# Two transformer layers: gated linear attention with experts, then attention with retention

A Trainium2 kernel in Tile, and a series of changes to it. Each change is traced through the code, then its result is given.

The kernel runs a first layer with gated linear attention, pooling and 32 routed experts, then a second layer with attention, retention and gated feed-forward parts. Weights arrive by DMA into rotating slots; many are split into a high and a low part so that several matmuls make up one product. The expert loop runs eleven units: tokens are gathered by matmul for up to two units at a time, and each unit projects its own in and out in the four `psb` banks and scatters into four accumulators `y` held in `psa`. Tokens beyond an expert's `limit` of slots are handled by `beyond()`, a conditional block that adds to `xres`, which later enters `y` through identity matmuls. Dependencies come from tracked tile accesses, slots from the pools, and selected issue orders from `after` and `manual_schedule`.

## The inputs

The reference program's inputs, by name, type and shape:

~~~text
x: float32 [1, 256, 1024]
c: float32 [1, 1024]
ctx: float32 [1, 256, 1024]
c_ctx: float32 [1024]
w_ada: float32 [1, 1024, 6144]
b_ada: float32 [1, 6144]
norm1_g: float32 [1, 1024]
w_in: float32 [1, 1024, 2080]
w_decay: float32 [1, 2, 16, 256]
b_decay: float32 [1, 2, 256]
gla_norm_g: float32 [1, 128]
w_pool: float32 [1, 4, 128, 128]
pool_scale: float32 [1, 512]
w_out: float32 [1, 1024, 1024]
norm2_g: float32 [1, 1024]
w_router_group: float32 [1, 1024, 4]
w_router_expert: float32 [1, 1024, 32]
w_expert_in: float32 [1, 32, 1024, 512]
w_expert_out: float32 [1, 32, 256, 1024]
final_norm_g: float32 [1024]
p_2: float32 [1, 1, 256, 256]
positions_2: int32 [1, 256]
ffn1_norm_2: float32 [1, 1024]
ffn1_w_gate_2: float32 [1, 1024, 2816]
ffn1_w_up_2: float32 [1, 1024, 2816]
ffn1_w_down_2: float32 [1, 2816, 1024]
mix_norm_2: float32 [1, 1024]
w_in_2: float32 [1, 1024, 6344]
ret_gn_2: float32 [1, 1024]
w_branch_a_2: float32 [1, 512, 1024]
w_branch_b_2: float32 [1, 1024, 1024]
w_out_2: float32 [1, 1024, 1024]
ffn2_norm_2: float32 [1, 1024]
ffn2_w_gate_2: float32 [1, 1024, 2816]
ffn2_w_up_2: float32 [1, 1024, 2816]
ffn2_w_down_2: float32 [1, 2816, 1024]
ple_norm_2: float32 [1, 1024]
w_ple_gate_2: float32 [1, 1024, 1024]
w_ple_proj_2: float32 [1, 256, 1024]
final_norm_2: float32 [1024]
~~~

## The kernel

This version passes the check below. Parts that the changes do not touch are left out, as marked.

~~~python
from contextlib import ExitStack, contextmanager
import numpy as np
import concourse.bass as bass
import concourse.tile as tile
from concourse import mybir
from concourse._compat import with_exitstack
F32 = mybir.dt.float32
F32R = mybir.dt.float32r
I32 = mybir.dt.int32
BF16 = mybir.dt.bfloat16
AF = mybir.ActivationFunctionType
ALU = mybir.AluOpType
AX = mybir.AxisListType
PSUM = bass.MemoryType.PSUM
P = 128
D = 1024
KD = 8
NE = 32
NU = 11
CAP = 32
NEG = -1e30
GONE = -3e38
TWO_PI_A = 6.28125
TWO_PI_B = float(np.float32(2 * np.pi - 6.28125))
TWO_PI_C = float(2 * np.pi - 6.28125 - float(np.float32(2 * np.pi - 6.28125)))
PI_SAFE = 3.1415925
def shape_constants():
# ... lines 28 to 30 left out
    blocks = [
# ... lines 32 to 34 left out
        np.concatenate([k // 64 == m[:, 0:32], k // 64 == m[:, 0:32] - 2, np.tile(np.arange(1, 33)[None, :], (P, 1)),
# ... lines 36 to 71 left out
def body(ctx: ExitStack, tc: tile.TileContext, I, out, dbg=None):
    nc = tc.nc
    mm = nc.tensor.matmul
    V, S, G = nc.vector, nc.scalar, nc.gpsimd
    cp = ctx.enter_context(tc.tile_pool(name="cp", bufs=1))
    xp = ctx.enter_context(tc.tile_pool(name="xp", bufs=1))
    gp4 = ctx.enter_context(tc.tile_pool(name="gp4", bufs=11))
    gp2 = ctx.enter_context(tc.tile_pool(name="gp2", bufs=7))
    gp1 = ctx.enter_context(tc.tile_pool(name="gp1", bufs=6))
    sp = ctx.enter_context(tc.tile_pool(name="sp", bufs=2))
    psa = ctx.enter_context(tc.tile_pool(name="psa", bufs=4, space=PSUM))
    psb = ctx.enter_context(tc.tile_pool(name="psb", bufs=4, space=PSUM))
    ends = {"left": ctx.enter_context(ExitStack()), "right": ctx.enter_context(ExitStack())}
    kinds, turn_of = {}, {}
    SHAPES = {"g4": ([P, 1024], F32), "raw": ([P, 2048], F32), "hi": ([P, 1024], F32R), "lo": ([P, 1024], F32R), "mw": ([P, 3, 512], F32)}
    def weight_pools(side, *pools):
        ends[side].close()
        for kind in SHAPES:
            kinds[kind] = [x for x in kinds.get(kind, []) if x[0] != side]
            turn_of[kind] = 0
        for kind, bufs in pools:
            name = f"{kind}{side[0]}{sum(x[0] == side for x in kinds[kind])}"
            pool = ends[side].enter_context(tc.tile_pool(name=name, bufs=bufs, side=side, reuse_waits="tile"))
            kinds[kind] += [(side, pool)] * bufs
    def weight(kind, name=None, dt=None):
        of = kinds[kind]
        pool = of[turn_of[kind] % len(of)][1]
        turn_of[kind] += 1
        shape, dt0 = SHAPES[kind]
        return pool.tile(shape, dt or dt0, tag=kind, name=name or kind)
    def t4x(name, dt=F32):
        return weight("g4", name, dt)
    weight_pools("left", ("raw", 3), ("hi", 4), ("lo", 4), ("g4", 3))
    weight_pools("right", ("raw", 2), ("hi", 2), ("lo", 2))
    def acc():
        return psa.tile([P, 512], F32, tag="acc", name="acc")
    def bank():
        return psb.tile([P, 512], F32, tag="mm", name="mm")
    def small(n, name, bufs=2, dt=F32):
        return sp.tile([P, n], dt, tag=name, name=name, bufs=bufs)
    def t4(name, dt=F32):
        return gp4.tile([P, 1024], dt, tag="g4", name=name)
    def t2(name, dt=F32):
        return gp2.tile([P, 512], dt, tag="g2", name=name)
    def t1(name, dt=F32):
        return gp1.tile([P, 256], dt, tag="g1", name=name)
    def blocks(name, n, dt=F32, x=0):
        tiles = [(t4x if i < x else t4)(f"{name}{i}", dt).rearrange("p (a b) -> p a b", b=256) for i in range((n + 3) // 4)]
        return [tiles[k // 4][:, k % 4, :] for k in range(n)], tiles
    def blocks2(name, n, x=0):
        tiles = [(t4x if i < x else t4)(f"{name}{i}", F32R).rearrange("p (a i b) -> p a i b", a=2, i=2) for i in range(n // 2)]
        return [tiles[k // 2][:, k % 2] for k in range(n)]
    def show(name, ap):
        if dbg is not None and name in dbg:
            nc.sync.dma_start(dbg[name], ap)
    def v2(ap):
        return ap.rearrange("p (a b) -> p a b", a=2)
    def v4(ap):
        return ap.rearrange("p (a b) -> p a b", a=4)
    def load(src, a, b):
        t = weight("raw")
        v = t[:, : a * b].rearrange("p (a b) -> p a b", a=a)
        nc.sync.dma_start(v, src)
        return v
    behind = []
    @contextmanager
    def after(instructions):
        with ExitStack() as order:
            for i in instructions:
                order.enter_context(tc.issue_after(i.ins))
            yield
    def split(raw):
        a, b = raw.shape[1], raw.shape[2]
        hi = weight("hi")
        lo = weight("lo")
        h = hi[:, : a * b].rearrange("p (a b) -> p a b", a=a)
        l = lo[:, : a * b].rearrange("p (a b) -> p a b", a=a)
        with after(behind):
            split_act(h, l, raw)
        return h, l
    def kxn(w, k0, nk, c0, n):
        return load(w[k0 * P:(k0 + nk) * P, c0:c0 + n].rearrange("(k p) f -> p k f", p=P), nk, n)
    def split_act(hi, lo, src):
        S.copy(hi, src)
        return V.tensor_tensor(lo, src, hi.bitcast(F32), op=ALU.subtract)
    newton = []
    def rsqrt(ss, n, scale, eps, name, ss2=None):
        v, z, t = (small(n, name + x, 4) for x in "vzt")
        f1 = -float(np.cbrt(2.0 * scale ** 0.5))
        f0 = -((-f1 * 8.0 / 3.0) ** 0.2)
        if ss2 is not None:
            if eps:
                V.tensor_scalar(v, ss, ss2, eps / scale, op0=ALU.add, op1=ALU.add)
            else:
                V.tensor_tensor(v, ss, ss2, op=ALU.add)
        elif eps:
            V.tensor_scalar(v, ss, eps / scale, None, op0=ALU.add)
        else:
            v = ss
        bits = 0x5F3759DF - float(np.log2(-f0)) * 2.0 ** 23 - 2.0 ** 31
        V.tensor_scalar(z.bitcast(I32), v.bitcast(I32), -0.5, bits, op0=ALU.mult, op1=ALU.add)
        for f in (f0, f1):
            if n == 1:
                V.tensor_scalar(t, z, v, z, op0=ALU.mult, op1=ALU.mult)
            else:
                V.tensor_tensor(t, z, v, op=ALU.mult)
                V.tensor_tensor(t, t, z, op=ALU.mult)
            if f == f0:
                V.scalar_tensor_tensor(t, t, 10.0 / 3.0 / (f * f), t, op0=ALU.subtract, op1=ALU.mult)
                V.scalar_tensor_tensor(z, t, 5.0 / f ** 4, z, op0=ALU.add, op1=ALU.mult)
            else:
                newton[:] = [V.scalar_tensor_tensor(z, t, 3.0 / (f * f), z, op0=ALU.subtract, op1=ALU.mult)]
        return z
    def rms(xt):
        ss = small(2, "rmsss", 4)
        junk = gp2.tile([P, 1024], BF16, tag="g2", name="junk")
# ... lines 188 to 190 left out
        return rsqrt(ss[:, 0:1], 1, 1.0 / D, 1e-6, "rms", ss[:, 1:2])
    def row_bcast(dst, row, n):
        nc.sync.dma_start(dst, bass.AP(tensor=row.tensor, offset=row.offset, ap=[[0, P], [1, n]]))
        return dst
    cst = cp.tile([P, 4, P], F32, name="cst")
# ... lines 196 to 198 left out
    LF, LB, SF, SB, AFW = (tri[:, i * P:(i + 1) * P] for i in range(5))
# ... lines 200 to 207 left out
    xres = xp.tile([P, 2, D], F32, name="xres")
    xT2 = xp.tile([P, KD, 2, 256], F32R, name="xT2")
    xTh, xTl = xT2[:, :, 0, :], xT2[:, :, 1, :]
    cstr = cp.tile([P, 3, P], F32R, name="cstr")
    identr, onesr, strictr = (cstr[:, i, :] for i in range(3))
    CI = cp.tile([P, 2, 32], F32R, name="CI")
    vT = cp.tile([P, 44], F32, name="vT")
    sT = cp.tile([P, KD, 32], F32, name="sT")
# ... lines 216 to 239 left out
    def tok_panel(lhs, w, c0, n, skip=(0, 0), between=None):
        pa = [(acc(), acc()) for _ in lhs]
        for kh in range(2):
            tok_mm(pa, lhs, w, c0, n, 0, KD - 1, kh, skip)
            if between:
                between()
        return pa
# ... lines 247 to 254 left out
    def halves(dst, pb):
        S.copy(dst, pb[:, 256:512])
        V.tensor_tensor(dst, dst, pb[:, 0:256], op=ALU.add)
    def down(w, nk, hh, hl, order=None, between=None):
        pa = [[acc() for _ in range(2)] for _ in range(2)]
        order = order or list(range(0, nk, 2))
        seq = [k + kk for k in order for kk in range(2)]
        def step(k, t, hi, lo, ns=(0, 1)):
            c = slice(t * P, (t + 1) * P)
            for n in ns:
                mm(pa[t][n], hh[k][:, c], hi[:, 0, n * 512:(n + 1) * 512], start=k == seq[0], stop=False)
            for n in ns:
                mm(pa[t][n], hl[k][:, c], hi[:, 0, n * 512:(n + 1) * 512], start=False, stop=False)
            for n in ns:
                mm(pa[t][n], hh[k][:, c], lo[:, 0, n * 512:(n + 1) * 512], start=False, stop=k == seq[-1])
        late = []
        for k0 in order:
            if between and k0 == order[len(order) // 2]:
                between()
            raw = kxn(w, k0, 2, 0, D)
            for kk in range(2):
                parts = split(raw[:, kk:kk + 1, :])
                step(k0 + kk, 0, *parts)
                if k0 + kk in seq[-4:]:
                    late.append((k0 + kk, parts))
                else:
                    step(k0 + kk, 1, *parts)
        for n in range(2):
            for k, parts in late:
                step(k, 1, *parts, ns=(n,))
        return pa
# ... lines 286 to 298 left out
    def ada_load(k, c0, nk, n):
        return kxn(I["w_ada"][0], k, nk, c0, n)
# ... lines 301 to 306 left out
    def ada_row(pa, w, k, nch):
        for j in range(nch):
            mm(pa[32 * j:32 * j + 32, :], sT[:, k, :], w[:, 512 * j:512 * j + 512], start=k == 0, stop=False)
# ... lines 310 to 321 left out
    def ada_step(part, j, k2):
        w = load(I["w_ada"][0, 2 * k2 * P:(2 * k2 + 2) * P, j * D:(j + 1) * D].rearrange("(k p) f -> p k f", p=P), 2, D)
        for kk in range(2):
            V.scalar_tensor_tensor(part, w[:, kk, :], sT[:, 2 * k2 + kk, 0:1], part, op0=ALU.mult, op1=ALU.add)
# ... lines 326 to 336 left out
    V.memset(wd, 0.0)
    def norm_T(src, name):
        xn = [t4("xn"), t4("xn")]
        dst, tiles = blocks(name, KD)
# ... lines 341 to 370 left out
    modT = cp.tile([P, 4, 4, 2], F32, name="modT")
    V.tensor_copy(modT, pt.rearrange("p (s j c) -> p j s c", s=4, c=32)[:, :, :, 0:2])
    modT = modT.rearrange("p j s v -> p (j s) v")
    gaT = cp.tile([P, KD, 2], F32, name="gaT")
# ... lines 375 to 390 left out
    def gate_load():
        return [kxn(I["w_ada"][0], 4 * (k2 % 2) + 2 * (k2 // 2), 2, 5 * D, D) for k2 in range(4)]
    grow = cp.tile([P, 512], F32, name="grow")
# ... lines 394 to 441 left out
    def sums(o, terms):
        n = 2 * len(terms)
        for i, (mask, x, c) in enumerate((m, x, c) for m, both, c in terms for x in both):
            mm(o, mask, x[:, c], start=i == 0, stop=i == n - 1)
# ... lines 446 to 470 left out
    F_, B_ = slice(0, 256), slice(256, 512)
# ... lines 472 to 493 left out
    dec = cp.tile([P, 2, 2, 4], F32, name="dec")
# ... lines 495 to 540 left out
    for t in range(2):
        for d, mask in ((0, LF), (1, LB)):
# ... lines 543 to 545 left out
            for h in range(4):
                r = slice((h % 2) * 64, (h % 2) * 64 + 64)
                o = (pe, po)[h % 2][:, (h // 2) * P:(h // 2 + 1) * P]
                mm(o, kbT[r, 2 * d + h // 2, t * P:(t + 1) * P], qbT[r, 2 * d + h // 2, t * P:(t + 1) * P],
                   start=True, stop=True)
            w4 = w.rearrange("p (a b) c -> p a b c", b=2)
            for b, pb in ((0, pe), (1, po)):
                V.copy_predicated(w4[:, :, b, :], mask[:, None, :].to_broadcast([P, 2, P]).bitcast(I32),
                                  v2(pb[:, 0:256]))
        V.tensor_tensor(sc[t][0], sc[t][0], sc[t][1], op=ALU.add)
    catT, catt = blocks("catT", KD)
    cah, caht = blocks("cah", KD, F32R)
    cal, calt = blocks("cal", KD, F32R)
    pp = tok_panel((xL,), w_in, 1568, 512, (0, 0), ada_some)
    p_ = v2(t4("p_"))
# ... lines 561 to 563 left out
    wp = v4(t2("wp"))
    nc.sync.dma_start(wp, I["w_pool"][0].rearrange("g c d -> c g d"))
    mT = v4(t4("mT"))
    for g2 in range(2):
# ... lines 568 to 574 left out
    for g in range(4):
        pb = bank()
        mm(pb[:, :256], wp[:, g, :], mT[:, g, :], start=True, stop=True)
        S.activation(catT[4 + g], pb[:, :256], AF.Copy, scale=pscT[:, g:g + 1])
    split_act(caht[1], calt[1], catt[1])
    ada_some(16)
    gta, shm, gm = wide[2], wide[3], wide[4]
    experts = [list(range(3 * u, min(3 * u + 3, NE))) for u in range(NU)]
    wi, wo = {}, {}
    def unit_load(src, e):
        t = weight("mw")
        nc.sync.dma_start(t[:, :len(e)], src.rearrange("e p f -> p e f"))
        return t
    def unit_loads(u, some=12):
        e = experts[u]
        a, b = e[0], e[-1] + 1
        for k in range(KD):
            if k < some and (u, k) not in wi:
                wi[u, k] = unit_load(I["w_expert_in"][0, a:b, k * P:(k + 1) * P, :], e)
        for n in range(2):
            for k in range(2):
                if 8 + 2 * n + k < some and (u, k, n) not in wo:
                    wo[u, k, n] = unit_load(I["w_expert_out"][0, a:b, k * P:(k + 1) * P, n * 512:(n + 1) * 512], e)
    wr = t2("wr")[:, :KD * 40].rearrange("p (k f) -> p k f", k=KD)
    G.memset(wr, 0.0)
    nc.sync.dma_start(wr[:, :, 0:4], I["w_router_group"][0].rearrange("(k p) f -> p k f", p=P))
    nc.sync.dma_start(wr[:, :, 8:40], I["w_router_expert"][0].rearrange("(k p) f -> p k f", p=P))
    shT, gmT, base = small(8, "shT", 1), small(8, "gmT", 1), small(40, "base", 1)
    def columns():
        pb = bank()
        for i, part in enumerate((shm, gm)):
            for n in range(2):
                j = 32 * (2 * i + n)
                mm(pb[j:j + 32, :], ones[:, 0:32], part[:, n * 512:(n + 1) * 512], start=True, stop=True)
        row = t2("modrow")
        S.copy(row, pb)
        pb = bank()
        for k in range(4):
            nc.tensor.transpose(pb[:, k * P:(k + 1) * P], row[:, k * P:(k + 1) * P], ident)
        cols = pb.rearrange("p (k j c) -> p c j k", j=4, c=32)
        V.tensor_copy(shT.rearrange("p (j k) -> p j k", j=2), cols[:, 0, 0:2])
        V.scalar_tensor_tensor(gmT.rearrange("p (j k) -> p j k", j=2), cols[:, 0, 2:4], 1.0,
                               g2T.rearrange("p (j k) -> p j k", j=2), op0=ALU.add, op1=ALU.mult)
        pb = bank()
        for k in range(2):
            for j in range(4):
                mm(pb[32 * j:32 * j + 32, 0:40], shT[:, 2 * j + k:2 * j + k + 1].to_broadcast([P, 32]), wr[:, 2 * j + k, :],
                   start=k == 0, stop=k == 1)
        row = small(40, "brow", 1)
        V.tensor_scalar(row, pb[:, 0:40], 1.0 / 32.0, None, op0=ALU.mult)
        mm(pb[:, 64:104], ones, row, start=True, stop=True)
        V.tensor_copy(base, pb[:, 64:104])
        V.memset(base[:, 4:8], GONE)
        V.tensor_tensor(wr, wr, gmT[:, :, None].to_broadcast([P, KD, 40]), op=ALU.mult)
        spread(gta)
    pe, po = bank(), bank()
    oo, orr = [], []
    for t in range(2):
        ss = small(4, "oss")
        junk = t1("ojunk")[:, :P]
        for h in range(4):
            c0 = 256 * t + (h // 2) * P
            o = (pe, po)[h % 2][:, c0:c0 + P]
            r = slice((h % 2) * 64, (h % 2) * 64 + 64)
            mm(o, sc[t][0][:, h, :], v_[:, t, h * P:(h + 1) * P], start=True, stop=False, skip_group_check=True)
            for d in range(2):
                for cc in range(2):
                    n = 2 * t + cc
                    mm(o[cc * 64:cc * 64 + 64, :], qbT[r, 2 * d + h // 2, n * 64:(n + 1) * 64],
                       stt[d][r, n, h // 2, :], start=False, stop=d == 1, skip_group_check=True)
            S.activation(junk, o, AF.Square, accum_out=ss[:, h:h + 1])
            oo.append(o)
        orr.append(rsqrt(ss, 4, 1.0 / P, 1e-6, "orm"))
    weight_pools("right", ("mw", 5))
    pg = tok_panel((xL,), w_in, 1024, 512, (0, 0), ada_some)
    unit_loads(0, 5)
    sg = v2(t4("sg"))
    glg = t1("glg")[:, :P]
    row_bcast(glg, I["gla_norm_g"][0], P)
    for t in range(2):
        S.activation(sg[:, t, :], pg[0][t], AF.Silu)
        V.tensor_tensor(v4(sg[:, t, :]), v4(sg[:, t, :]), glg[:, None, :].to_broadcast([P, 4, P]), op=ALU.mult)
        o_sb = v4(t2("osb"))
        pt = bank()
        for h in range(4):
            V.scalar_tensor_tensor(o_sb[:, h, :], oo[4 * t + h], orr[t][:, h:h + 1], sg[:, t, h * P:(h + 1) * P],
                                   op0=ALU.mult, op1=ALU.mult)
            nc.tensor.transpose(pt[:, h * P:(h + 1) * P], o_sb[:, h, :], ident)
        S.copy(catt[0][:, :, t * P:(t + 1) * P], v4(pt))
    split_act(caht[0], calt[0], catt[0])
    show("cat0", catt[0])
    show("cat1", catt[1])
    po = down(I["w_out"][0], KD, cah, cal, (4, 6, 0, 2), columns)
    lg40 = small(80, "lg", 1).rearrange("p (t f) -> p t f", t=2)
    lg4, lg = lg40[:, :, 0:8], lg40[:, :, 8:40]
    xr = xT2.rearrange("p k i c -> p (k i c)").rearrange("p (i t d) -> p i t d", i=2, t=2)
    xrh, xrl = xr[:, 0], xr[:, 1]
    rr, rr_last, x1T = [], [], []
    def x1_tile(t):
        om = t4("om")
        x1T.append(t4("x1T").rearrange("p (k c) -> p k c", c=P))
        pbs = [bank(), bank()]
        for n in range(2):
            c = slice(n * 512, (n + 1) * 512)
            V.tensor_tensor(om[:, c], po[t][n], gta[:, c], op=ALU.mult)
            V.tensor_tensor(xres[:, t, c], xres[:, t, c], om[:, c], op=ALU.add)
            for kk in range(4):
                k = 4 * n + kk
                nc.tensor.transpose(pbs[n][:, kk * P:(kk + 1) * P], xres[:, t, k * P:(k + 1) * P], ident)
            S.copy(x1T[t][:, 4 * n:4 * n + 4, :], v4(pbs[n]))
        rr.append(rms(xres[:, t, :]))
        rr_last.append(newton[-1])
    def logits(t):
        pl = bank()
        for k in range(KD):
            mm(pl[:, 0:40], x1T[t][:, k, :], wr[:, k, :], start=k == 0, stop=k == KD - 1)
        V.scalar_tensor_tensor(lg40[:, t, :], pl[:, 0:40], rr[t], base, op0=ALU.mult, op1=ALU.add)
    gtm = t4("gtm")
    with tc.high_priority():
        x1_tile(0)
        logits(0)
    x1_tile(1)
    logits(1)
    def gate_spread(row):
        for n in range(2):
            pb = bank()
            mm(pb, gsel[:, n:n + 1].to_broadcast([P, P]), row, start=True, stop=True)
            S.copy(gtm[:, n * 512:(n + 1) * 512], pb)
    gate_spread(grow)
    show("x1", xres)
    def gather_parts(t):
        S.activation(xrh[:, t, :], xres[:, t, :], AF.Copy, scale=rr[t])
        V.scalar_tensor_tensor(xrl[:, t, :], xres[:, t, :], rr[t], xrh[:, t, :].bitcast(F32), op0=ALU.mult,
                               op1=ALU.subtract)
    weight_pools("left", ("mw", 4), ("mw", 5), ("mw", 2))
    turn_of["mw"] = len(wi)
    for u in range(2):
        unit_loads(u)
    places, xgs = {}, {}
    def place(b):
        us = slice(2 * b, min(2 * b + 2, NU))
        nu = us.stop - us.start
        n = 4 * nu
        p4 = t2("p4", F32R).rearrange("p (t e s) -> p t e s", t=2, s=32)[:, :, 0:n]
        s4 = slot4.rearrange("p t u i -> p t (u i)")[:, :, 8 * b:8 * b + n]
        for t in ((0, 1) if b == 0 else (slice(0, 2),)):
            shape = [P, n, 32] if b == 0 else [P, 2, n, 32]
            V.tensor_tensor(p4[:, t], (iota[:, None, :] if b == 0 else iota[:, None, None, :]).to_broadcast(shape),
                            s4[:, t, :, None].to_broadcast(shape), op=ALU.is_equal)
        places[b] = p4.rearrange("p t e s -> p t (e s)")
        xgs[b] = []
    def tops(src, n, name, then, dt=F32):
        w = src.shape[2]
        m8 = small(16, name + "m").rearrange("p (t n) -> p t n", t=2)
        wn = small(2 * w, name + "w", 1).rearrange("p (t n) -> p t n", t=2)
# ... lines 730 to 732 left out
        for t in range(2):
            V.max(m8[:, t, :], src[:, t, :])
        V.tensor_copy(k8[:, :, 0:n], m8[:, :, 0:n])
        for t in range(2):
            V.match_replace(wn[:, t, :], k8[:, t, :], src[:, t, :], 2 * -GONE / 3)
        V.tensor_scalar(to, wn, 0.6 * -GONE, then[1], op0=then[0], op1=ALU.mult)
        return to, m8
# ... lines 740 to 771 left out
    V.tensor_scalar(slot4[:, :, :, 0], slot4[:, :, :, 0], -float(CAP), None, op0=ALU.add)
    placed = V.tensor_scalar(slot4[:, :, NU - 1, 3], slot4[:, :, NU - 1, 3], -float(CAP), None, op0=ALU.add)
    place(0)
    which = small(11, "which", 1)
# ... lines 776 to 778 left out
    V.tensor_reduce(ownsum, which, axis=AX.X, op=ALU.add)
    owners = small(1, "owners", 1, I32)
    V.tensor_copy(owners, ownsum)
    e4 = small(8, "e4").rearrange("p (t n) -> p t n", t=2)
    V.tensor_tensor(e4, lg4[:, :, 0:4], gm8[:, :, 0:1].to_broadcast([P, 2, 4]), op=ALU.subtract)
    S.activation(e4, e4, AF.Exp)
    gp = small(2, "gp")
    V.tensor_reduce(gp, e4, axis=AX.X, op=ALU.add)
    gate3 = cp.tile([P, 2, 33], F32, name="gate3")
    V.memset(gate3, 0.0)
    gates = gate3[:, :, 0:32]
    V.tensor_tensor(gates, lg, em8[:, :, 0:1].to_broadcast([P, 2, 32]), op=ALU.subtract)
    S.activation(gates, gates, AF.Exp)
    ws = small(2, "ws")
# ... lines 793 to 798 left out
    V.tensor_scalar(limit, own.rearrange("p u i -> p (u i)"), float(CAP), float(CAP), op0=ALU.mult, op1=ALU.add)
    V.tensor_tensor(many, many, limit, op=ALU.subtract)
    V.tensor_scalar(many, many, 0.0, None, op0=ALU.max)
    loads = small(32, "loads", 1, I32)
# ... lines 803 to 817 left out
    split_act(g3[:, :, :, 0], g3[:, :, :, 1], gate4.rearrange("p t u i -> p t (u i)"))
    def beyond():
        over = nc.values_load(mosti[0:1, 0:1], min_val=0, max_val=256)
        with tc.If(over > 0):
            go = small(64, "go", 1).rearrange("p (t f) -> p t f", t=2)
            V.tensor_tensor(go, slot[:, :, 0:32], limit[:, None, 0:32].to_broadcast([P, 2, 32]), op=ALU.is_gt)
            V.tensor_tensor(go, go, gates, op=ALU.mult)
            h2T, _ = blocks("h2T", KD)
            for k in range(KD):
                pb = bank()
                for t in range(2):
                    for i, src in enumerate((xrh, xrl)):
                        mm(pb[:, t * P:(t + 1) * P], src[:, t, k * P:(k + 1) * P], identr, start=i == 0, stop=i == 1)
                S.activation(h2T[k], pb[:, 0:256], AF.Identity, bias=shT[:, k:k + 1], scale=gmT[:, k:k + 1])
            with tc.For_i(0, NE, 1) as e:
                excess = nc.values_load(loads[0:1, bass.ds(e, 1)], min_val=0, max_val=256)
                with tc.If(excess > 0):
                    e_in, e_out = I["w_expert_in"][0, bass.ds(e, 1)][0], I["w_expert_out"][0, bass.ds(e, 1)][0]
                    pair_ = [bank(), bank()]
                    for c in range(2):
                        for m in range(2):
                            part = t4("part").rearrange("p (k f) -> p k f", k=KD)
                            c0 = 256 * c + P * m
                            nc.sync.dma_start(part, e_in[:, c0:c0 + P].rearrange("(k p) f -> p k f", p=P))
                            for k in range(KD):
                                mm(pair_[m][:, c * 256:(c + 1) * 256], part[:, k, :], h2T[k],
                                   start=k == 0, stop=k == KD - 1)
                    ho = v2(t2("ho"))
                    for m in range(2):
                        S.activation(ho[:, m, :], pair_[m][:, 0:256], AF.Silu)
                        V.tensor_tensor(ho[:, m, :], ho[:, m, :], pair_[m][:, 256:512], op=ALU.mult)
                    parts = [t4("part"), t4("part")]
                    for k in range(2):
                        nc.sync.dma_start(parts[k], e_out[k * P:(k + 1) * P, :])
                    for t in range(2):
                        for n in range(2):
                            pa = bank()
                            c = slice(n * 512, (n + 1) * 512)
                            for k in range(2):
                                mm(pa, ho[:, k, t * P:(t + 1) * P], parts[k][:, c], start=k == 0, stop=k == 1)
                            yo = t2("yo")
                            V.scalar_tensor_tensor(yo, pa, go[:, t, bass.ds(e, 1)], gtm[:, c], op0=ALU.mult, op1=ALU.mult)
                            V.tensor_tensor(xres[:, t, c], xres[:, t, c], yo, op=ALU.add)
    y = [(acc(), acc()), (acc(), acc())]
    def gather_mm(b, k2, pb, i, ts=(0, 1)):
        w = places[b].shape[2]
        for kk in range(2):
            k = 2 * k2 + kk
            for t in ts:
                mm(pb[:, kk * 256:kk * 256 + w], (xrh, xrl)[i][:, t, k * P:(k + 1) * P], places[b][:, t, :],
                   start=i == 0 and t == 0 and kk == 0, stop=i == 1 and t == 1, skip_group_check=True)
    def gather(b, k2, pb=None):
        if k2 % 2 == 0:
            xgs[b].append(v4(t4("xg")))
        g = xgs[b][-1][:, 2 * (k2 % 2):2 * (k2 % 2) + 2, :]
        if pb is None:
            pb = bank()
            gather_mm(b, k2, pb, 0)
        gather_mm(b, k2, pb, 1)
        w = places[b].shape[2]
        for kk in range(2):
            k = 2 * k2 + kk
            S.activation(g[:, kk, 0:w], pb[:, kk * 256:kk * 256 + w], AF.Identity, bias=shT[:, k:k + 1],
                         scale=gmT[:, k:k + 1])
    def way_back(q):
        pb = bank()
# ... lines 884 to 895 left out
    def tiles_of(q, w):
        if q == NU - 1:
            return [w[:, 0], w[:, 0], w[:, 1], w[:, 1]]
        i = nc.s_assert_within((owner >> (2 * q)) & 3, 0, 2, skip_runtime_bounds_check_because=
                               "at most one of a unit's two bits is set: its second or its third expert is the owner")
        return [w[:, bass.ds(i, 1)]] + [w[:, i] for i in range(3)]
    def in_proj(st_, q, kh):
# ... lines 903 to 915 left out
    def turn(st_):
        tp = bank()
        for k in range(2):
            nc.tensor.transpose(tp[:, k * P:(k + 1) * P], st_["sg"][:, k * P:(k + 1) * P], ident)
        st_["z"] = v2(t1("z"))
        V.tensor_copy(st_["z"], v2(tp[:, 0:256]))
    def out_proj(st_, q):
        oo = [bank(), bank()]
        for n in range(2):
            for k in range(2):
                for i, w in enumerate(tiles_of(q, wo[q, k, n])):
                    r = slice(32 * i, 32 * i + 32)
                    mm(oo[n][r, :], st_["z"][:, k, r], w, start=k == 0, stop=k == 1, skip_group_check=True)
        st_["oo"] = oo
    def scatter(st_, q):
        oh, ol = t4("oh", F32R), t4("ol", F32R)
        for n in range(2):
            c = slice(n * 512, (n + 1) * 512)
            og_ = t2("og")
            V.tensor_tensor(og_, st_["oo"][n], gtm[:, c], op=ALU.mult)
            last = split_act(oh[:, c], ol[:, c], og_)
        for t in range(2):
            bk = st_["back"][:, t * P:(t + 1) * P]
            for n in range(2):
                c = slice(n * 512, (n + 1) * 512)
                mm(y[t][n], bk, oh[:, c], start=q == 0, stop=False)
                mm(y[t][n], bk, ol[:, c], start=False, stop=q == NU - 1)
        return last
    NB = (NU + 1) // 2
    owner = nc.values_load(owners[0:1, 0:1], engines=[mybir.EngineType.PE], min_val=0, max_val=4 ** 11 - 1)
    for t in range(2):
        with after([placed]):
            gather_parts(t)
    pbs = [bank() for _ in range(4)]
    for t in range(2):
        for k2 in range(4):
            gather_mm(0, k2, pbs[k2], 0, (t,))
    for k2 in range(4):
        gather(0, k2, pbs[k2])
    prev = None
    for q in range(NU):
        cur = {}
        unit_loads(q)
        if q == 2:
            fng = row_bcast(t4("fng"), I["final_norm_g"], D)
        if q % 2 == 0 and q // 2 + 1 < NB:
            place(q // 2 + 1)
        with tc.manual_schedule(engines={mybir.EngineType.PE}):
            in_proj(cur, q, 0)
            if q > 1:
                cur["gs"], cur["back"] = way_back(q)
            in_proj(cur, q, 1)
            if not cur.get("gs"):
                cur["gs"], cur["back"] = way_back(q)
            act(cur)
        if q == 0:
            prev = cur
            continue
        if q == 1:
            beyond()
            with tc.manual_schedule(engines={mybir.EngineType.PE}):
                gather(1, 0)
                turn(prev)
                gather(1, 1)
                out_proj(prev, 0)
        with tc.manual_schedule(engines={mybir.EngineType.PE}):
            scatter(prev, q - 1)
            if q // 2 + 1 < NB:
                gather(q // 2 + 1, 2 * (q % 2))
            turn(cur)
            if q // 2 + 1 < NB:
                gather(q // 2 + 1, 2 * (q % 2) + 1)
            out_proj(cur, q)
        if q == 6:
            for t in range(2):
                rh, rl = t4("rh", F32R), t4("rl", F32R)
                split_act(rh, rl, xres[:, t, :])
                for n in range(2):
                    c = slice(n * 512, (n + 1) * 512)
                    mm(y[t][n], identr, rh[:, c], start=False, stop=False)
                    mm(y[t][n], identr, rl[:, c], start=False, stop=False)
        prev = cur
    scattered = scatter(prev, NU - 1)
    weight_pools("right")
    weight_pools("left", ("raw", 5), ("hi", 6), ("lo", 6), ("g4", 3))
    def gain(row):
        return row_bcast(t4("gain"), row, D)
    def scaled(t, r, g):
        xn = t4("xn")
        for n in range(2):
            c = slice(n * 512, (n + 1) * 512)
            last = V.scalar_tensor_tensor(xn[:, c], xres[:, t, c], r, g[:, c], op0=ALU.mult, op1=ALU.mult)
        return xn, last
    def scaled_T(t, r, g, xn=None):
# ... lines 1010 to 1018 left out
    def by_tile(norm, raws, n, each=None):
# ... lines 1020 to 1022 left out
        parts, outs = [[] for _ in raws], [[None, None] for _ in raws]
        ahead = 2 if norm is None or len(norm) == 3 else 0
        def rest(a=ahead, b=None):
            for i, r in pieces[a:b]:
                parts[i].append(split(r))
        for i, r in pieces[:ahead]:
            parts[i].append(split(r))
        for t in range(2):
# ... lines 1031 to 1033 left out
            elif t == 0:
                pre, scale, g = norm[:3]
                pre(0)
                behind[:] = [scaled_T(0, scale(0), g), pre(1)]
                r1 = scale(1)
                behind.extend(norm[3:] and norm[3])
                x1 = None
# ... lines 1041 to 1067 left out
    def residual_norm(pa, row):
        def pre(t):
            for n in range(2):
                c = slice(n * 512, (n + 1) * 512)
                last = V.scalar_tensor_tensor(xres[:, t, c], pa[t][n], 0.5, xres[:, t, c], op0=ALU.mult, op1=ALU.add)
            return last
        return pre, lambda t: rms(xres[:, t, :]), gain(row)
    def ffn(norm, wg, wu, wdn):
        hh, _ = blocks("hh", 22, F32R, 3)
# ... lines 1077 to 1079 left out
        def each(t, o, c):
            S.activation(sgs[t], o[0][:, 0:256], AF.Silu)
            V.tensor_tensor(sgs[t], sgs[t], o[1][:, 0:256], op=ALU.mult)
# ... lines 1083 to 1100 left out
    def in_turn(engine, f, *args, **kw):
        with after(turns.setdefault(engine, [])):
            turns[engine] = [f(*args, **kw)]
    turns = {"v": [scattered]}
    def pre_x2(t):
        if t:
            return turns["v"][0]
        junk = gp2.tile([P, 1024], BF16, tag="g2", name="junk")
        def square(src, dst):
            in_turn("s", S.activation, junk[:, 0:512], src, AF.Square, accum_out=dst)
        V.tensor_tensor(xres[:, 0, 0:512], y[0][0], fng[:, 0:512], op=ALU.mult)
# ... lines 1112 to 1133 left out
    posi = cp.tile([P, 2], I32, name="posi")
    nc.sync.dma_start(posi, I["positions_2"][0].rearrange("(t p) -> p t", p=P))
    inv = cp.tile([P, 96], F32, name="inv")
    row_bcast(inv, I["invfreq"], 96)
    posf = cp.tile([P, 2], F32, name="posf")
# ... lines 1139 to 1141 left out
    sin = cp.tile([P, 2, 96], F32, name="sin")
    cos = cp.tile([P, 2, 96], F32, name="cos")
# ... lines 1144 to 1160 left out
    show("x3", xres)
    def rope(dst, src, t, heads, half):
        o = 0 if half == 32 else 32
        cb = cos[:, t, None, None, o:o + half].to_broadcast([P, heads, 2, half])
# ... lines 1165 to 1186 left out
    ikT = cp.tile([P, 256], F32, name="ikT")
    akT = cp.tile([P, 256], F32, name="akT")
    av = cp.tile([P, 2, 64], F32, name="av")
    iw = cp.tile([P, 2, 8], F32, name="iw")
# ... lines 1191 to 1246 left out
    rope_T(aqT, tok_panel((xL,), w2i, 0, 512)[0], 8, 32)
    pT = [(t4x if i < 3 else t4)("pT").rearrange("p (h k q) -> p h k q", h=2, k=2) for i in range(4)]
    for t in range(2):
        n = 128 * (t + 1)
# ... lines 1251 to 1267 left out
        for h in range(8):
            l = lgt[h // 4][:, h % 4, :n]
            S.activation(l, l, AF.Copy, scale=sm[:, h:h + 1])
            pb = bank()
            for kt in range(t + 1):
                nc.tensor.transpose(pb[:, kt * P:(kt + 1) * P], l[:, kt * P:(kt + 1) * P], ident)
            S.copy(pT[h // 2][:, h % 2, :t + 1, t * P:(t + 1) * P],
                   pb[:, :n].rearrange("p (a b) -> p a b", a=t + 1))
    ya = blocks2("ya", 4)
    ya_ = [x.rearrange("p i c -> p (i c)") for x in ya]
    for hp in range(4):
# ... lines 1279 to 1295 left out
    def retain_scores(h):
        rs = rss[h] = v2(t2("rs"))
        for jt in range(2):
            pb = bank()
            c = slice(jt * P, 256)
            mm(pb[:, c], rkT[:, h, jt * P:(jt + 1) * P], rqT[:, h, c], start=True, stop=True)
            V.tensor_tensor(rs[:, jt, c], pb[:, c], dmat[:, 4 * jt + h, c], op=ALU.mult)
    def retain(h):
        rs = rss[h]
        pb = bank()
        for it in range(2):
            o = pb[:, it * 256:(it + 1) * 256]
            for jt in range(it + 1):
                mm(o, rs[:, jt, it * P:(it + 1) * P], rv[jt][:, h * 256:(h + 1) * 256], start=jt == 0, stop=jt == it)
        mv = small(4, "mv").rearrange("p (t x) -> p t x", t=2)
        for it in range(2):
            bs = small(6, "bs")
            V.bn_stats(bs, pb[:, it * 256:(it + 1) * 256])
            V.bn_aggr(mv[:, it, :], bs)
        r = rsqrt(mv[:, :, 1], 2, 1.0, 1e-5, "gn")
        for it in range(2):
            V.tensor_scalar(yn[it][:, h * 256:(h + 1) * 256], pb[:, it * 256:(it + 1) * 256],
                            mv[:, it, 0:1], r[:, it:it + 1], op0=ALU.subtract, op1=ALU.mult)
    def col_pair(w, c0, nk, x2):
        raw = kxn(w, 0, nk, c0, 256)
        cpr = v2(t2("cpr"))
        for m in range(2):
            halves(cpr[:, m, :], col_block(raw[:, :, m * P:(m + 1) * P], x2, nk))
        return cpr
    def pair(tiles, k2):
        return tiles[k2 // 2][:, 2 * (k2 % 2):2 * (k2 % 2) + 2, :]
    yr = blocks2("yr", KD, 3)
    yr_ = [x.rearrange("p i c -> p (i c)") for x in yr]
    retain_scores(0)
    retain(0)
    for k2 in range(4):
        if k2 < 3:
            retain_scores(k2 + 1)
        pg_ = col_pair(w2i, 3272 + 256 * k2, KD, xT2_)
        sgr = v2(t2("sgr"))
        S.activation(sgr, pg_, AF.Silu)
        if k2 < 3:
            retain(k2 + 1)
        pb = bank()
        for m in range(2):
            k = 2 * k2 + m
            for t in range(2):
# ... lines 1343 to 1345 left out
        for m in range(2):
            split_act(yr[2 * k2 + m][:, 0, :], yr[2 * k2 + m][:, 1, :], sgr[:, m, :])
    def half_tanh(dst, src):
        S.activation(dst, src, AF.Tanh, scale=0.5)
    sga, sgat = blocks("sga", KD)
    sgb, sgbt = blocks("sgb", KD)
# ... lines 1352 to 1367 left out
    pin = v2(t2("pin"))
    nc.sync.dma_start(pin, I["p_2"][0, 0].rearrange("(t p) d -> p t d", p=P))
    pph, ppl = v2(t2("pph", F32R)), v2(t2("ppl", F32R))
    pb = bank()
    for k in range(2):
        for t in range(2):
            nc.tensor.transpose(pb[:, k * 256 + t * P:k * 256 + (t + 1) * P], pin[:, t, k * P:(k + 1) * P], ident)
    split_act(pph, ppl, v2(pb))
    norm = residual_norm(down(I["w_out_2"][0], 8, mgh, mgl), I["ffn2_norm_2"][0])
    pa = ffn(norm, I["ffn2_w_gate_2"][0], I["ffn2_w_up_2"][0], I["ffn2_w_down_2"][0])
    show("x4", xres)
    pre, scale, g_next = residual_norm(pa, I["ple_norm_2"][0])
    pres = [pre(0)]
    r0 = scale(0)
    pres.append(pre(1))
    r1 = scale(1)
    prj = [t4x("prj"), t4x("prj")]
    pa = down(I["w_ple_proj_2"][0], 2, [pph[:, 0, :], pph[:, 1, :]], [ppl[:, 0, :], ppl[:, 1, :]])
    for t in range(2):
        for n in range(2):
            S.activation(prj[t][:, n * 512:(n + 1) * 512], pa[t][n], AF.Copy, scale=0.5)
    show("x5", xres)
    fg = row_bcast(t4x("fg"), I["final_norm_2"], D)
    gt = [t4("gt"), t4("gt")]
    fss = small(6, "fss", 1).rearrange("p (t n) -> p t n", t=2)
    junk = gp2.tile([P, 1024], BF16, tag="g2", name="junk")
    def gated(t, ps, a, b, i):
        c = slice(a, b)
        half_tanh(gt[t][:, c], ps)
        V.scalar_tensor_tensor(gt[t][:, c], gt[t][:, c], 1.0, prj[t][:, c], op0=ALU.add, op1=ALU.mult)
        last = V.tensor_tensor(xres[:, t, c], xres[:, t, c], gt[t][:, c], op=ALU.add)
        S.activation(junk[:, c], xres[:, t, c], AF.Square, accum_out=fss[:, t, i:i + 1])
        return last
    pg0 = by_tile((lambda t: pres[t], lambda t: (r0, r1)[t], g_next), [[kxn(I["w_ple_gate_2"][0], 4 * kh, 4, 0, 512) for kh in range(2)]], 512)[0]
    for t in range(2):
        gated(t, pg0[t], 0, 512, 0)
    part, rs = [None, None], [None, None]
    def finish(t, o, c):
# ... lines 1406 to 1415 left out
        else:
            xg = t2("xfg")
            V.tensor_tensor(xg, xres[:, 1, 0:512], fg[:, 0:512], op=ALU.mult)
            S.activation(gt[1][:, 0:512], xg, AF.Copy, scale=rs[1])
            with after([last]):
                end(0, slice(512, 1024))
            end(1, slice(512, 768))
            nc.sync.dma_start(out[0, P:, 0:512], gt[1][:, 0:512])
            end(1, slice(768, 1024))
    def end(t, c):
        V.scalar_tensor_tensor(gt[t][:, c], xres[:, t, c], rs[t], fg[:, c], op0=ALU.mult, op1=ALU.mult)
        nc.sync.dma_start(out[0, t * P:(t + 1) * P, c], gt[t][:, c])
    by_tile(None, [[kxn(I["w_ple_gate_2"][0], 4 * kh, 4, 512, 512) for kh in range(2)]], 512, finish)
_INS = [
    "x", "c", "ctx", "c_ctx", "w_ada", "b_ada", "norm1_g", "w_in", "w_decay", "b_decay", "gla_norm_g", "w_pool",
    "pool_scale", "w_out", "norm2_g", "w_router_group", "w_router_expert", "w_expert_in", "w_expert_out",
    "final_norm_g", "p_2", "positions_2", "ffn1_norm_2", "ffn1_w_gate_2", "ffn1_w_up_2", "ffn1_w_down_2",
    "mix_norm_2", "w_in_2", "ret_gn_2", "w_branch_a_2", "w_branch_b_2", "w_out_2", "ffn2_norm_2",
    "ffn2_w_gate_2", "ffn2_w_up_2", "ffn2_w_down_2", "ple_norm_2", "w_ple_gate_2", "w_ple_proj_2", "final_norm_2",
]
def kernel(**inputs):
    import concourse.bacc as _bacc
    import concourse.tile as _tile
    from concourse import mybir as _mybir
    from concourse.bass_utils import run_bass_kernel_spmd as _run
    nc = _bacc.Bacc("TRN2", target_bir_lowering=False, num_devices=1)
# ... lines 1442 to 1444 left out
    for name, a in named.items():
        arrays[f"in_{name}_dram"] = a
        aps[name] = nc.dram_tensor(f"in_{name}_dram", a.shape, _mybir.dt.from_np(a.dtype), kind="ExternalInput").ap()
    o = nc.dram_tensor("out_0_dram", (1, 256, 1024), _mybir.dt.float32, kind="ExternalOutput").ap()
    with _tile.TileContext(nc) as tc:
        body(tc, aps, o)
    r = _run(nc, [arrays], core_ids=[0])
    return r.results[0]["out_0_dram"]
~~~

## The check

Each version is built for the chip and then run in the instruction-level simulator with its race detector on. The run must end, and the outputs must be finite and agree with the reference within bounds. A version can fail by a data race (a PSUM bank conflict among them), a semaphore race, a deadlock, NaN or inf, wrong values, a read of memory that it has not written, or a refusal by the build. The simulator fills memory that was never written with NaN and refuses most reads of bytes that still belong to an earlier tile. Tile gives a tile its slot at its first write; tiles of one tag take their slots in the order in which the code first writes them, while other ready work may be reordered; a deadlock over slots is found when the kernel is built.

## Change 1, to the kernel above

~~~diff
--- before.py
+++ after.py
@@ -131,8 +131,9 @@
     def load(src, a, b):
         t = weight("raw")
         v = t[:, : a * b].rearrange("p (a b) -> p a b", a=a)
-        nc.sync.dma_start(v, src)
+        asked[:] = [nc.sync.dma_start(v, src)]
         return v
+    asked = []
     behind = []
     @contextmanager
     def after(instructions):
@@ -647,7 +648,10 @@
         orr.append(rsqrt(ss, 4, 1.0 / P, 1e-6, "orm"))
     weight_pools("right", ("mw", 5))
     pg = tok_panel((xL,), w_in, 1024, 512, (0, 0), ada_some)
-    unit_loads(0, 5)
+    def ahead():
+        columns()
+        with after(asked):
+            unit_loads(0, 5)
     sg = v2(t4("sg"))
     glg = t1("glg")[:, :P]
     row_bcast(glg, I["gla_norm_g"][0], P)
@@ -664,7 +668,7 @@
     split_act(caht[0], calt[0], catt[0])
     show("cat0", catt[0])
     show("cat1", catt[1])
-    po = down(I["w_out"][0], KD, cah, cal, (4, 6, 0, 2), columns)
+    po = down(I["w_out"][0], KD, cah, cal, (4, 6, 0, 2), ahead)
     lg40 = small(80, "lg", 1).rearrange("p (t f) -> p t f", t=2)
     lg4, lg = lg40[:, :, 0:8], lg40[:, :, 8:40]
     xr = xT2.rearrange("p k i c -> p (k i c)").rearrange("p (i t d) -> p i t d", i=2, t=2)
@@ -689,12 +693,17 @@
         for k in range(KD):
             mm(pl[:, 0:40], x1T[t][:, k, :], wr[:, k, :], start=k == 0, stop=k == KD - 1)
         V.scalar_tensor_tensor(lg40[:, t, :], pl[:, 0:40], rr[t], base, op0=ALU.mult, op1=ALU.add)
+    def gather_parts(t):
+        S.activation(xrh[:, t, :], xres[:, t, :], AF.Copy, scale=rr[t])
+        V.scalar_tensor_tensor(xrl[:, t, :], xres[:, t, :], rr[t], xrh[:, t, :].bitcast(F32), op0=ALU.mult,
+                               op1=ALU.subtract)
     gtm = t4("gtm")
     with tc.high_priority():
         x1_tile(0)
         logits(0)
     x1_tile(1)
     logits(1)
+    gather_parts(0)
     def gate_spread(row):
         for n in range(2):
             pb = bank()
@@ -702,10 +711,6 @@
             S.copy(gtm[:, n * 512:(n + 1) * 512], pb)
     gate_spread(grow)
     show("x1", xres)
-    def gather_parts(t):
-        S.activation(xrh[:, t, :], xres[:, t, :], AF.Copy, scale=rr[t])
-        V.scalar_tensor_tensor(xrl[:, t, :], xres[:, t, :], rr[t], xrh[:, t, :].bitcast(F32), op0=ALU.mult,
-                               op1=ALU.subtract)
     weight_pools("left", ("mw", 4), ("mw", 5), ("mw", 2))
     turn_of["mw"] = len(wi)
     for u in range(2):
@@ -972,7 +977,6 @@
             prev = cur
             continue
         if q == 1:
-            beyond()
             with tc.manual_schedule(engines={mybir.EngineType.PE}):
                 gather(1, 0)
                 turn(prev)
@@ -980,6 +984,9 @@
                 out_proj(prev, 0)
         with tc.manual_schedule(engines={mybir.EngineType.PE}):
             scatter(prev, q - 1)
+        if q == 5:
+            beyond()
+        with tc.manual_schedule(engines={mybir.EngineType.PE}):
             if q // 2 + 1 < NB:
                 gather(q // 2 + 1, 2 * (q % 2))
             turn(cur)
~~~

The change issues `unit_loads(0, 5)` inside `down` behind the latest raw load, adds an early `gather_parts(0)` before `gate_spread`, and moves `beyond()` from `q == 1` to after the scatter at `q == 5`. Two things are to be checked: whether the early `gather_parts(0)` overwrites `xT2` only after the last read of `xTh` and `xTl`, and whether `beyond()` finishes its additions to `xres` before `q == 6` splits it.

`xrh` and `xrl` are views of `xT2`, so accesses under all its names belong to one tile. `gather_parts(0)` writes their `t = 0` halves from `xres[:, 0, :]` and `rr[0]`. Those values follow from `pg = tok_panel((xL,), w_in, 1024, 512, (0, 0), ada_some)` through `sg`, `o_sb`, `catt[0]`, `down` and `po[0]`. The write thus follows that panel by data, and tracking puts it behind every read, earlier in the code, of the bytes of `xT2` that it writes. The call kept before the loop recomputes the same halves from the same two operands.

At `q == 5`, `beyond()` stands after `scatter(prev, q - 1)`, whose multiply reads the two banks of `prev["oo"]`, so those slots come free without anything from the block. The block adds `yo` into `xres`. At `q == 6`, `split_act(rh, rl, xres[:, t, :])` comes later in the code and reads that tile, so it waits for the block. The matmuls with `identr` then carry complete sums into `y`.

`unit_loads(0, 5)` asks for five `mw` tiles from five slots, behind a raw load that needs none of them.

Verdict: it passes the check.

Result: the version passed the check.

## Change 2, on top of change 1

~~~diff
--- before.py
+++ after.py
@@ -947,21 +947,20 @@
                 mm(y[t][n], bk, ol[:, c], start=False, stop=q == NU - 1)
         return last
     NB = (NU + 1) // 2
-    owner = nc.values_load(owners[0:1, 0:1], engines=[mybir.EngineType.PE], min_val=0, max_val=4 ** 11 - 1)
-    for t in range(2):
-        with after([placed]):
-            gather_parts(t)
+    with after([placed]):
+        gather_parts(1)
     pbs = [bank() for _ in range(4)]
     for t in range(2):
         for k2 in range(4):
             gather_mm(0, k2, pbs[k2], 0, (t,))
     for k2 in range(4):
         gather(0, k2, pbs[k2])
+    owner = nc.values_load(owners[0:1, 0:1], engines=[mybir.EngineType.PE], min_val=0, max_val=4 ** 11 - 1)
     prev = None
     for q in range(NU):
         cur = {}
         unit_loads(q)
-        if q == 2:
+        if q == 8:
             fng = row_bcast(t4("fng"), I["final_norm_g"], D)
         if q % 2 == 0 and q // 2 + 1 < NB:
             place(q // 2 + 1)
@@ -976,6 +975,8 @@
         if q == 0:
             prev = cur
             continue
+        if q == 5:
+            beyond()
         if q == 1:
             with tc.manual_schedule(engines={mybir.EngineType.PE}):
                 gather(1, 0)
@@ -984,9 +985,6 @@
                 out_proj(prev, 0)
         with tc.manual_schedule(engines={mybir.EngineType.PE}):
             scatter(prev, q - 1)
-        if q == 5:
-            beyond()
-        with tc.manual_schedule(engines={mybir.EngineType.PE}):
             if q // 2 + 1 < NB:
                 gather(q // 2 + 1, 2 * (q % 2))
             turn(cur)
~~~

The change drops the second `gather_parts(0)`, loads `owner` after the first gathers, loads `fng` at `q == 8`, and runs `beyond()` before the scatter at `q == 5`. Two things are to be checked: whether `psb` has slots for every `bank()` in `beyond()` while `prev["oo"]` awaits `scatter`, and whether the one early `gather_parts(0)` leaves `xrh` and `xrl` correct for `gather_mm`.

`psb` has `bufs=4`, and each `bank()` takes one slot of tag `mm`. At `q == 4`, `out_proj(cur, q)` fills `oo = [bank(), bank()]`, and `prev = cur` carries both into `q == 5`. Their reader is `V.tensor_tensor(og_, st_["oo"][n], gtm[:, c], op=ALU.mult)` in `scatter`, which now stands after `beyond()`. The body under `with tc.If(over > 0):` is scheduled as one unit. It names eight `pb`, two `pair_` and four `pa` tiles, so it turns over all four slots, and two are taken.

`scatter` cannot overtake the block. `og_` is a `t2` tile of tag `g2`, as are the block's `ho` and `yo`, and tiles of one tag are first written in code order. The block waits for the slots of `oo`, `oo` waits for the multiply, the multiply needs `og_`, and `og_` waits behind `ho` and `yo` inside the block. This holds whatever `over` is.

The gather operands are in order: the early call fills `t = 0`, `gather_parts(1)` fills `t = 1`, and `gather_mm` reads both afterwards. The circle over `psb` remains.

Verdict: it deadlocks.

Result: the version deadlocked.

~~~text
DeadlockException: Deadlock detected!
Tile mm_2495 (needed by I-2489, BassTileConditionalBlock from kernel.py::826) is waiting for a slot of tag 'mm' (without tag= or offset=, a tile's tag is its name) of pool 'psb' (bufs=4); only 2 of that tag's slots are held (by mm_2382, mm_2383), but this control-flow block can't start until as many are free as its body uses.
Tile mw_2871 (needed by I-2872, InstDMACopy from kernel.py::587) is waiting for a slot of tag 'mw' (without tag= or offset=, a tile's tag is its name) of pool 'mwr0' (bufs=5); all of that tag's slots are held by mw_2417, mw_2728, mw_2730, mw_2732, mw_2734.
[cut]
~~~

## Change 3, on top of change 1

This one passes the check and is taken as given; later changes start from it.

~~~diff
--- before.py
+++ after.py
@@ -947,21 +947,20 @@
                 mm(y[t][n], bk, ol[:, c], start=False, stop=q == NU - 1)
         return last
     NB = (NU + 1) // 2
-    owner = nc.values_load(owners[0:1, 0:1], engines=[mybir.EngineType.PE], min_val=0, max_val=4 ** 11 - 1)
-    for t in range(2):
-        with after([placed]):
-            gather_parts(t)
+    with after([placed]):
+        gather_parts(1)
     pbs = [bank() for _ in range(4)]
     for t in range(2):
         for k2 in range(4):
             gather_mm(0, k2, pbs[k2], 0, (t,))
     for k2 in range(4):
         gather(0, k2, pbs[k2])
+    owner = nc.values_load(owners[0:1, 0:1], engines=[mybir.EngineType.PE], min_val=0, max_val=4 ** 11 - 1)
     prev = None
     for q in range(NU):
         cur = {}
         unit_loads(q)
-        if q == 2:
+        if q == 8:
             fng = row_bcast(t4("fng"), I["final_norm_g"], D)
         if q % 2 == 0 and q // 2 + 1 < NB:
             place(q // 2 + 1)
@@ -1331,7 +1330,7 @@
         return cpr
     def pair(tiles, k2):
         return tiles[k2 // 2][:, 2 * (k2 % 2):2 * (k2 % 2) + 2, :]
-    yr = blocks2("yr", KD, 3)
+    yr = blocks2("yr", KD)
     yr_ = [x.rearrange("p i c -> p (i c)") for x in yr]
     retain_scores(0)
     retain(0)
@@ -1388,13 +1387,13 @@
     r0 = scale(0)
     pres.append(pre(1))
     r1 = scale(1)
-    prj = [t4x("prj"), t4x("prj")]
+    prj = [t4("prj"), t4("prj")]
     pa = down(I["w_ple_proj_2"][0], 2, [pph[:, 0, :], pph[:, 1, :]], [ppl[:, 0, :], ppl[:, 1, :]])
     for t in range(2):
         for n in range(2):
             S.activation(prj[t][:, n * 512:(n + 1) * 512], pa[t][n], AF.Copy, scale=0.5)
     show("x5", xres)
-    fg = row_bcast(t4x("fg"), I["final_norm_2"], D)
+    fg = row_bcast(t4("fg"), I["final_norm_2"], D)
     gt = [t4("gt"), t4("gt")]
     fss = small(6, "fss", 1).rearrange("p (t n) -> p t n", t=2)
     junk = gp2.tile([P, 1024], BF16, tag="g2", name="junk")
~~~

## Change 4, on top of change 3

~~~diff
--- before.py
+++ after.py
@@ -975,6 +975,8 @@
         if q == 0:
             prev = cur
             continue
+        if q == 5:
+            beyond()
         if q == 1:
             with tc.manual_schedule(engines={mybir.EngineType.PE}):
                 gather(1, 0)
@@ -1330,7 +1332,7 @@
         return cpr
     def pair(tiles, k2):
         return tiles[k2 // 2][:, 2 * (k2 % 2):2 * (k2 % 2) + 2, :]
-    yr = blocks2("yr", KD)
+    yr = blocks2("yr", KD, 3)
     yr_ = [x.rearrange("p i c -> p (i c)") for x in yr]
     retain_scores(0)
     retain(0)
@@ -1387,13 +1389,13 @@
     r0 = scale(0)
     pres.append(pre(1))
     r1 = scale(1)
-    prj = [t4("prj"), t4("prj")]
+    prj = [t4x("prj"), t4x("prj")]
     pa = down(I["w_ple_proj_2"][0], 2, [pph[:, 0, :], pph[:, 1, :]], [ppl[:, 0, :], ppl[:, 1, :]])
     for t in range(2):
         for n in range(2):
             S.activation(prj[t][:, n * 512:(n + 1) * 512], pa[t][n], AF.Copy, scale=0.5)
     show("x5", xres)
-    fg = row_bcast(t4("fg"), I["final_norm_2"], D)
+    fg = row_bcast(t4x("fg"), I["final_norm_2"], D)
     gt = [t4("gt"), t4("gt")]
     fss = small(6, "fss", 1).rearrange("p (t n) -> p t n", t=2)
     junk = gp2.tile([P, 1024], BF16, tag="g2", name="junk")
~~~

The change adds a `beyond()` call before the scatter at `q == 5`, keeps the existing call after it, and returns three `yr` tiles, `prj` and `fg` to `t4x`. Two things are to be checked: whether each over-capacity contribution is added to `xres` exactly once, and whether `psb` has slots for the added call's `bank()` tiles while `prev["oo"]` is held.

Each call of `beyond()` tests `over > 0` from `mosti` and `excess > 0` from `loads`, then runs `V.tensor_tensor(xres[:, t, c], xres[:, t, c], yo, op=ALU.add)`. With two calls at `q == 5`, the same `yo` would be added twice for every token past its expert's `limit`. That is a fault, but it acts only on values at run time; slots are settled earlier, when the kernel is built.

`psb` has four slots. `out_proj(cur, q)` at `q == 4` leaves two of them in `prev["oo"]`, and `scatter(prev, q - 1)`, which reads them, stands after the added call. The `If` body is one scheduling unit whose eight `pb`, two `pair_` and four `pa` tiles turn over all four slots; two are free.

`scatter` reads `oo` only by writing `og_`, a tile of tag `g2`. The block's `ho` and `yo` carry that tag and precede it in the code, so `og_` is first written after them. The block waits for `oo`, `oo` for `scatter`, and `scatter` for the block. The added call can never start.

Verdict: it deadlocks.

Result: the version deadlocked.

~~~text
DeadlockException: Deadlock detected!
Tile mm_2507 (needed by I-2501, BassTileConditionalBlock from kernel.py::826) is waiting for a slot of tag 'mm' (without tag= or offset=, a tile's tag is its name) of pool 'psb' (bufs=4); only 2 of that tag's slots are held (by mm_2394, mm_2395), but this control-flow block can't start until as many are free as its body uses.
Tile mw_3059 (needed by I-3060, InstDMACopy from kernel.py::587) is waiting for a slot of tag 'mw' (without tag= or offset=, a tile's tag is its name) of pool 'mwr0' (bufs=5); all of that tag's slots are held by mw_2429, mw_2913, mw_2915, mw_2917, mw_2919.
[cut]
~~~
